# A change to a kernel

A Trainium2 kernel in raw Bass. Each change is traced through the code before it is run; then its result is given, and at the end why.

## The inputs

From the reference program:

~~~python
D_MODEL = 1024
BATCH = 1
SEQ = 2048
DEPTH = 1
DEC_BATCH = 8
DEC_SEQ = 8
PAST_LEN = 2048
PAGE_SIZE = 128
HEAD_DIM = 64
MIX_WIDTH = D_MODEL
A_WIDTH = 3 * MIX_WIDTH // 8
A_HEADS = A_WIDTH // HEAD_DIM
B_WIDTH = 3 * MIX_WIDTH // 8
B_HEADS = B_WIDTH // HEAD_DIM
B_KV_HEADS = B_HEADS // 3
B_KV_WIDTH = B_KV_HEADS * HEAD_DIM
C_WIDTH = MIX_WIDTH - A_WIDTH - B_WIDTH
A_PATTERNS = ((128, 1), (512, 4), (2048, 16))
A_MAX_WINDOW = 2048
B_WINDOW = 128
CONV_WIDTH = 3
FF_DIM = 4 * D_MODEL
NUM_BUCKETS = 32
MAX_DISTANCE = 2048
BLOCK = 128
EPS = 1e-6
SCALE = 1.0 / math.sqrt(HEAD_DIM)
_IN_SIZES = (A_WIDTH, A_WIDTH, A_WIDTH, B_WIDTH, B_KV_WIDTH, B_KV_WIDTH, C_WIDTH, C_WIDTH, C_WIDTH)
IN_WIDTH = sum(_IN_SIZES)
IN_SPLITS = tuple(int(s) for s in np.cumsum(_IN_SIZES)[:-1])
kernel_name = 'hybrid_dilated_swa_conv_decoder_step'
_drawn_inputs = setup_inputs
def setup_inputs(seed: int = 0) -> dict:
    key = jax.random.key(seed)
    ks = jax.random.split(key, 20)
    f32 = jnp.float32
    buf_a = min(A_MAX_WINDOW, PAST_LEN)
    buf_b = min(B_WINDOW, PAST_LEN)
    def nrm(k, shape, s=1.0):
        return s * jax.random.normal(k, shape, f32)
    return {
        'x_prompt': nrm(ks[0], (BATCH, SEQ, D_MODEL)),
        'x_sample': nrm(ks[1], (DEC_BATCH, DEC_SEQ, D_MODEL)),
        'cache_a_k': nrm(ks[2], (DEPTH, DEC_BATCH, buf_a, A_HEADS, HEAD_DIM)),
        'cache_a_v': nrm(ks[3], (DEPTH, DEC_BATCH, buf_a, A_HEADS, HEAD_DIM)),
        'cache_b_k': nrm(ks[4], (DEPTH, DEC_BATCH, buf_b, B_KV_HEADS, HEAD_DIM)),
        'cache_b_v': nrm(ks[5], (DEPTH, DEC_BATCH, buf_b, B_KV_HEADS, HEAD_DIM)),
        'state_conv': nrm(ks[6], (DEPTH, DEC_BATCH, CONV_WIDTH - 1, C_WIDTH)),
        'w_in': nrm(ks[7], (DEPTH, D_MODEL, IN_WIDTH), D_MODEL ** -0.5),
        'w_out': nrm(ks[8], (DEPTH, MIX_WIDTH, D_MODEL), MIX_WIDTH ** -0.5),
        'conv_w': nrm(ks[9], (DEPTH, CONV_WIDTH, C_WIDTH), 0.5),
        'b_sinks': nrm(ks[10], (DEPTH, B_HEADS)),
        'rel_bias': nrm(ks[11], (NUM_BUCKETS, A_HEADS + B_HEADS), 0.5),
        'g_mix_pre': 1.0 + nrm(ks[12], (DEPTH, D_MODEL), 0.1),
        'g_mix_post': 1.0 + nrm(ks[13], (DEPTH, D_MODEL), 0.1),
        'w_up': nrm(ks[14], (DEPTH, D_MODEL, FF_DIM), D_MODEL ** -0.5),
        'w_down': nrm(ks[15], (DEPTH, FF_DIM, D_MODEL), FF_DIM ** -0.5),
        'g_mlp_pre': 1.0 + nrm(ks[16], (DEPTH, D_MODEL), 0.1),
        'g_mlp_post': 1.0 + nrm(ks[17], (DEPTH, D_MODEL), 0.1),
    }
def setup_inputs(seed=0):
    import zlib
    import numpy as np
    out = dict(_drawn_inputs(seed))
    spreads = {}
    factors = {}
    for name, (base, spread) in spreads.items():
        noise = np.random.default_rng([zlib.crc32(name.encode()), seed]).standard_normal(out[name].shape)
        drawn = base * np.exp(spread * noise) if base else spread * noise
        out[name] = __import__('jax').numpy.asarray(drawn.astype(out[name].dtype))
    for name, factor in factors.items():
        out[name] = (out[name] * factor).astype(out[name].dtype)
    return out
~~~

## The kernel

This version passes the check below. Parts that the changes do not touch are left out, as marked.

~~~python
from contextlib import ExitStack
import math
import numpy as np
import concourse.bass as bass
from concourse import mybir
F32 = mybir.dt.float32
F32R = mybir.dt.float32r
ALU = mybir.AluOpType
ACT = mybir.ActivationFunctionType
AX = mybir.AxisListType.X
P = 128
D = 1024
SEQ = 2048
DEC_B, DEC_T = 8, 8
DEC = DEC_B * DEC_T
TOK = SEQ + DEC
TILES = SEQ // P
HD = 64
AH, BH, KVH = 6, 6, 2
# ... lines 20 to 27 left out
DBLK = D // P
FF = 4 * D
EPS = 1e-6
SCALE = HD ** -0.5
# ... lines 32 to 41 left out
class Phase:
# ... lines 43 to 56 left out
    def sem(self, name):
        self.semaphores.append(self.nc.alloc_semaphore(f"{self.name}_{name}"))
# ... lines 59 to 69 left out
        self.phase = ph
# ... lines 71 to 79 left out
    to = out[:, 0:(rows - DEC_T) * width].rearrange("b (x n) -> b x n", x=pieces)
# ... lines 81 to 87 left out
def project(nc, d, handed):
# ... lines 89 to 92 left out
    NG = len(COLS)
# ... lines 94 to 104 left out
    STAGES = ((0, EARLY_TILES), (EARLY_TILES, XT))
# ... lines 106 to 134 left out
    with Phase(nc, "pj", handed.phase) as ph:
# ... lines 136 to 259 left out
        def _(sp):
# ... lines 261 to 292 left out
            def spread_rstd(stage):
                first, last = STAGES[stage]
# ... lines 295 to 341 left out
        def _(pool):
# ... lines 343 to 364 left out
            def sum_weights(n):
# ... lines 366 to 368 left out
                nc.gpsimd.tensor_tensor(at[:, 1, :], at[:, 3, :], at[:, 1, :], ALU.subtract).then_inc(summed, 1)
# ... lines 370 to 372 left out
                nc.gpsimd.tensor_tensor(at[:, 2:4, :], at[:, 2:4, :], at[:, 0:1, :].to_broadcast([P, 2, D // 2]),
                                        ALU.subtract).then_inc(summed, 1)
# ... lines 375 to 388 left out
        def _(pe):
# ... lines 390 to 438 left out
            def turn_rstd(stage):
                first, last = STAGES[stage]
# ... lines 441 to 443 left out
                pe.transpose(rstd_ps(stage)[0:last - first, 0:P], rstd[:, first:last], ident[:, :]).then_inc(rstd_turned, 1)
# ... lines 445 to 489 left out
        def _(act):
# ... lines 491 to 511 left out
            def root(first, last):
                act.wait_ge(act_squared, ACT_SQUARES)
                act.wait_ge(dve_squared, last - ACT_SQUARES)
                nc.scalar.activation(rms[:, first:last], mean[:, first:last], ACT.Sqrt, bias=eps[:]).then_inc(rms_ready, 1)
# ... lines 516 to 534 left out
            def copy_rstd(stage):
                first, last = STAGES[stage]
                act.wait_ge(rstd_turned, stage + 1)
                nc.scalar.copy(rstd_rows[0:last - first, stage, :], rstd_ps(stage)[0:last - first, 0:P]).then_inc(rstd_copied, 1)
# ... lines 539 to 592 left out
        def _(dve):
# ... lines 594 to 598 left out
            nc.vector.tensor_copy(gain[:], acc[3][:, 64:64 + DBLK]).then_inc(gain_ready, 1)
# ... lines 600 to 608 left out
            def invert(stage, first, last):
                dve.wait_ge(rms_ready, stage + 1)
                nc.vector.reciprocal(rstd[:, first:last], rms[:, first:last]).then_inc(rstd_ready, 1)
            def lo_tile(t):
                n = rows_of(t)
                for half in range(2):
# ... lines 615 to 618 left out
                    nc.vector.tensor_tensor(h_lo[at], src[:, :, 0:n], f32(h_hi[at]), ALU.subtract).then_inc(lo_ready, 1)
            def split_lo(i):
                dve.wait_ge(w_hi_ready, i + 1)
                nc.vector.tensor_tensor(w_lo[:, i % 2, :, :], w[:, i % 2, :, :], f32(w_hi[:, i % 2, :, :]),
                                        ALU.subtract).then_inc(w_lo_ready, 1)
# ... lines 624 to 711 left out
def attend(nc, d, keep, early, handed):
# ... lines 713 to 718 left out
        kind, h = HEADS[t]
# ... lines 720 to 724 left out
    JOBS = [(t, "near") if part == 0 else (t, "far") for t in range(len(HEADS))
# ... lines 726 to 728 left out
        kind, h = HEADS[t]
# ... lines 730 to 735 left out
        at = r * GROUPS * P
        return dict(out=4 * g + r, queries=slice(at + g * P, at + (g + 1) * P), keys=slice(at, at + (g + 1) * P), n=(g + 1) * P,
                    values=[4 * b + r for b in range(g + 1)])
    NEAR_UNITS = [[near_tile(2 * i), near_tile(2 * i + 1)] for i in range(TILES // 2)]
    FAR_UNITS = ([[far_tile(0, r) for r in range(4)]] + [[far_tile(1, r), far_tile(1, r + 1)] for r in (0, 2)] +
                 [[far_tile(g, r)] for g in (2, 3) for r in range(4)])
    UNITS = [(j, u) for j in range(len(JOBS)) for u in (NEAR_UNITS if JOBS[j][1] == "near" else FAR_UNITS)]
# ... lines 743 to 761 left out
    STAGES = 3
    with Phase(nc, "at", early.phase) as ph:
# ... lines 764 to 780 left out
        first = ph.sb("first", [P, 1 + BH])
# ... lines 782 to 852 left out
                    to = bass.AP(d["part"].tensor, at, [[PW, P], [P * PW, TILES], [1, VW + 1]])
# ... lines 854 to 856 left out
                        to = bass.AP(d["part"].tensor, g * 4 * P * PW + at, [[RES * PW, P], [PW, RES], [1, VW + 1]])
# ... lines 858 to 899 left out
        def _(pool):
            pool.wait_ge(handed.acc_ready, handed.products)
            nc.gpsimd.memset(v_near[0][:, :, HD:VW], 1.0).then_inc(ones_ready, 1)
            def split(x):
# ... lines 904 to 909 left out
                if what == "q":
# ... lines 911 to 914 left out
                    nc.gpsimd.tensor_tensor(q2[HD:P, t % 2, :], from_raw[HD:P, :], f32(q2[HD:P, t % 2, :]),
                                            ALU.subtract).then_inc(raw_used, 1)
                    pool.wait_ge(raw_used, splits_through(x))
                else:
# ... lines 919 to 923 left out
                    nc.gpsimd.tensor_tensor(k_lo[:, k % 2, :], from_raw, f32(k_hi[:, k % 2, :]),
                                            ALU.subtract).then_inc(raw_used, 1)
# ... lines 926 to 1020 left out
        def _(act):
            act.dma_start(first[:, 1:], d["b_sinks"].partition_broadcast(P)).then_inc(sink_in, 16)
# ... lines 1023 to 1047 left out
        def _(dve):
            nc.vector.memset(first[:, 0:1], -MASKED).then_inc(first_ready, 1)
            dve.wait_ge(sink_in, 16)
            nc.vector.tensor_scalar(first[:, 1:], first[:, 1:], -1.0, None, ALU.mult).then_inc(first_ready, 1)
            def split_start(i):
                x, c = PIECES[i]
                dve.wait_ge(hi_ready, i + 1)
                if x == 0:
                    nc.vector.tensor_tensor(k_lo[:, 0, c], handed.raws[:, 0, c], f32(k_hi[:, 0, c]), ALU.subtract).then_inc(raw_used, 1)
                else:
                    nc.vector.tensor_tensor(q2[HD:P, 0, c], handed.raws[HD:P, 1, c], f32(q2[HD:P, 0, c]), ALU.subtract).then_inc(raw_used, 1)
# ... lines 1059 to 1113 left out
class MergeInputs:
    def __init__(self, ph, handed):
        self.phase, self.ident = ph, handed.ident
# ... lines 1117 to 1120 left out
        self.part = ph.sb("part", [P, PART_SLOTS, NP, PART_W])
# ... lines 1122 to 1144 left out
        cols = tile[:].rearrange("p j c -> p (j c)") if name != "part" else tile[:].rearrange("p s n e -> p (s n e)")
# ... lines 1146 to 1156 left out
    def part_of(self, t):
        if t < PROMPT_TILES:
            flat = self.y[:].rearrange("p j c -> p (j c)")[:, t * NP * PART_W:(t + 1) * NP * PART_W]
            return flat.rearrange("p (n e) -> p n e", e=PART_W)
        return self.part[:, t % PART_SLOTS, :, :]
# ... lines 1162 to 1165 left out
    def mixed(self, g):
        return self.y if g % 2 else self.hx
def load_part(engine, d, m, t):
    if t >= PROMPT_TILES + PART_SLOTS:
        engine.wait_ge(m.merged, 2 * (t - PART_SLOTS + 1))
    engine.dma_start(m.part_of(t), d["part"][t * P:(t + 1) * P, :, :]).then_inc(m.part_sem(t), 16)
def load_conv(engine, d, m, g, j, t0, n):
    to = m.mixed(g)[:, j, AW + BW:AW + BW + 2 * n].rearrange("p (c t) -> p c t", c=2)
    engine.dma_start(to, d["oct"].rearrange("c p t -> p c t")[:, :, t0:t0 + n]).then_inc(m.conv_in[g], 16)
def load_out_weights(engine, d, m, n):
    half, k = divmod(n, 4)
# ... lines 1177 to 1184 left out
def merge_difference(pool, nc, m, t):
# ... lines 1186 to 1191 left out
    nc.gpsimd.tensor_tensor(m.share[:, t, 0:2 * AH].rearrange("p (a h) -> p a h", a=2),
                            m.top[:, t, :].unsqueeze(1).to_broadcast([P, 2, AH]),
                            least[:, 0:2 * AH].rearrange("p (a h) -> p a h", a=2), ALU.subtract).then_inc(m.differed, 1)
# ... lines 1195 to 1211 left out
    share, inverse, part = m.share[:, t, :], m.total[:, t, :], m.part_of(t)
# ... lines 1213 to 1225 left out
def out_and_mlp(nc, d, early):
    SPANS = ((0, 512), (512, 512), (1024, 512), (1536, 576))
    NG = len(SPANS)
    GT = max(n for _, n in SPANS)
    FB = FF // P
    PARTS = 8
    PF = FB // PARTS
    HALF = D // 2
    DF = 2
    PD = DBLK // DF
    OPS = 2 * PD
# ... lines 1237 to 1239 left out
    PAIRS = PROMPT_TILES // 2
    HT = PAIRS * P
    assert NG * PARTS == 4 * DEC_B and MT == ML_TILES and PF == 2 * DF and RAW == 3
    MIX_BLOCKS = (AW + BW) // P
    SAMPLES = MIX_BLOCKS
    LAST = PARTS - 1
    H_AT = (2, 3, 4, 5, 6)
    LEADS = (1, 3)
    assert SPANS[-1][0] + SPANS[-1][1] == TOK and DF * HALF == DBLK * P
    P1, P7, P2, P6, P5, P4, P3 = range(7)
    PRODUCTS = 7
    ONTO = {P2: P1, P3: P5, P4: P7}
    SLOT = (0, 1, 2, 3, 4, 7, 5)
    TOP, LEFT = {P1: 0, P2: DF, P3: DF}, {P1: 0, P2: 0, P3: HALF}
# ... lines 1254 to 1260 stand in the diff
        return 1 if PAIRS <= j < PROMPT_TILES else 0
    def half_of(j, late):
        c = early_half(j) != late
        return slice(c * HALF, (c + 1) * HALF)
    def tiles(g):
        return [(j * P, min(P, SPANS[g][1] - j * P)) for j in range(-(-SPANS[g][1] // P))]
    def has_samples(g):
        return len(tiles(g)) > PROMPT_TILES
    def chunks(g):
        n = SPANS[g][1]
        return [(0, n)] if n <= 512 else [(0, HT), (HT, n - HT)]
    def steps():
        def ops(g):
            return [("op", g, 0, i) for i in range(OPS)]
# ... lines 1275 to 1278 left out
        for step in ops(0):
            yield step
            for k in turns.get(step[3], ()):
                yield "turn", 1, 0, k
        yield "conv", 1, 0, 0
        for step in ops(1):
            yield step
            if 3 <= step[3] < 3 + len(tiles(0)):
                yield "h", 0, 0, step[3] - 3
# ... lines 1288 to 1294 stand in the diff
                for i in range(PRODUCTS):
# ... lines 1296 to 1302 stand in the diff
                            yield "turn", g + 1, 0, k
                        if i == P3:
                            yield "conv", g + 1, 0, 0
                    if part == LAST and g + 1 < NG and i in H_AT[0:len(tiles(g + 1))]:
                        yield "h", g + 1, 0, H_AT.index(i)
    STEPS = list(steps())
    UNITS = [step for step in STEPS if step[0] in ("op", "up", "down")]
    UNIT_OF = {step: n for n, step in enumerate(UNITS)}
    NU = len(UNITS)
    def part_of(step):
        return step[1] * PARTS + step[2]
    def banks_of(step):
        kind, g, part, i = step
        return len(chunks(g)) if kind == "up" else {"turn": 1, "h": 2}.get(kind, 0)
    def sums_of(step):
        kind, g, part, i = step
# ... lines 1319 to 1325 left out
    for step in STEPS:
# ... lines 1327 to 1330 left out
    def sum_at(step, j):
        return FIRST_Q[step] + sums_of(step).index(j)
    BANK, BEFORE = {}, {}
    latest, held = {b: -1 for b in range(Y_BANKS)}, {}
    for step in UNITS:
        kind, g, part, i = step
        for j in sums_of(step):
# ... lines 1338 to 1340 left out
            else:
                bank = min((b for b in latest if b not in held.values()), key=lambda b: latest[b])
                if kind == "down" and i in ONTO.values() and j < PAIRS:
# ... lines 1344 to 1347 left out
    for step in UNITS:
        kind, g, part, i = step
        if kind != "down" and i % 2 == 0:
            LOADS.append((step, (kind, g, part, i + 1)))
        if kind == "down" and i in (P1, P2, P5):
            LOADS.append((step, (kind, g, part, i + 1)))
        if kind == "down" and i == P3:
            LOADS.append((step,))
    for n, load in enumerate(LOADS):
# ... lines 1357 to 1382 stand in the diff
    LAST_RES = len(RES) - MT
    def tile_of(g, j):
# ... lines 1385 to 1398 stand in the diff
        eps = ph.sb("eps", [P, 1])
        gain = ph.sb("gain", [P, D])
        gain_post = ph.sb("gain_post", [P, D])
        gain_pre = ph.sb("gain_pre", [P, D])
        h_hi = ph.sb("h_hi", [P, DBLK, GT], F32R)
        h_lo = ph.sb("h_lo", [P, DBLK, GT], F32R)
        ident, raw, raw_in = early.ident, early.raw, early.raw_in
        w_hi = ph.sb("w_hi", [P, SPLIT, DBLK * P], F32R)
        w_lo = ph.sb("w_lo", [P, SPLIT, DBLK * P], F32R)
        a = ph.sb("a", [P, 2, 2, HT])
        with nc.sbuf_tensor("ml_a_hi_raw", [P, DBLK, GT + DEC], F32) as a_hi_raw:
            pass
        a_hi = ph.sb("a_hi", [P, DBLK, GT + DEC], F32R)
        with nc.sbuf_tensor("ml_a_lo_raw", [P, DBLK, GT - DEC], F32) as a_raw:
            pass
        a_lo = ph.sb("a_lo", [P, DBLK, GT - DEC], F32R)
# ... lines 1415 to 1440 left out
        a_summed = ph.sem("a_summed")
# ... lines 1442 to 1448 left out
        y_added = ph.sem("y_added")
# ... lines 1450 to 1476 left out
        mixed = early.mixed
        y = mixed(NG - 1)
        spare = mixed(NG - 2)
        kept_raw = a_raw[:, KEPT, :]
# ... lines 1481 to 1498 left out
        def wait_hidden(engine, step):
            engine.wait_ge(hidden_done, up_banks(step))
# ... lines 1501 to 1504 left out
        def wait_used(engine, n):
            step = UNITS[n]
            if step[0] == "up":
                engine.wait_ge(filled, FIRST_X[step] + banks_of(step))
            elif sums_of(step):
                engine.wait_ge(y_done, FIRST_Q[step] + len(sums_of(step)))
# ... lines 1511 to 1517 stand in the diff
                engine.wait_ge(w_lo_by_dve, DVE_LOS[n])
            else:
                engine.wait_ge(w_lo_ready, n + 1 - DVE_LOS[n])
# ... lines 1521 to 1525 left out
        def raw_of(n):
            step = UNITS[n]
            load = LOAD_OF[step]
            at, second = raw[:, load % RAW, :], LOADS[load].index(step)
            if step[0] == "up":
                return at.rearrange("p (k m) -> p k m", m=2 * P)[:, :, second * P:(second + 1) * P]
            return at.rearrange("p (k c) -> p k c", c=HALF)[:, second * DF:(second + 1) * DF, :]
        def split_of(part, n):
            return part[:, n % SPLIT, :].rearrange("p (k m) -> p k m", m=P if UNITS[n][0] == "up" else HALF)
# ... lines 1535 to 1537 left out
        def load_res(engine, what, g, j):
            u = RES.index((what, g, j))
            t0, m = tiles(g)[j]
            row = SPANS[g][0] + t0
            if u >= LAST_RES + 2:
                engine.wait_ge(res_used, u - 1 - PART_SLOTS)
            elif u >= 2:
                engine.wait_ge(res_used, u - 1)
            if what == "x":
                frm = xs if row == SEQ else xp[row:row + m, :]
            else:
                c = tile_of(g, j)
                engine.wait_ge(x1_out[c % 4], 16 * (c // 4 + 1))
                frm = d["x1"][row:row + m, :]
            engine.dma_start(res[0:m, u % 2, :], frm).then_inc(res_in[u % 2], 16)
        def store_y(engine, g, j):
            t0, m = tiles(g)[j]
            row = SPANS[g][0] + t0
            engine.wait_ge(res_used, RES.index(("x1", g, j)) + 1)
            engine.dma_start(y_s if row == SEQ else y_p[row:row + m, :], mixed(g)[0:m, j, :]).then_inc(y_out, 16)
# ... lines 1558 to 1587 left out
        def _(sp):
            def load_raw(load):
# ... lines 1590 to 1592 left out
                if kind == "up":
                    sp.dma_start(to.rearrange("p (k m) -> p k m", m=2 * P), up_v[(part * PF + i) // 2]).then_inc(landed, 16)
# ... lines 1595 to 1620 left out
            for place in range(2, 2 + PART_SLOTS):
# ... lines 1622 to 1625 left out
                sp.dma_start(closing_res(place), d["x1"][row:row + m, :]).then_inc(ahead_in[place - 2], 16)
# ... lines 1627 to 1637 left out
        def _(pool):
# ... lines 1639 to 1642 left out
            def add_residual(what, g, j):
                u, m = RES.index((what, g, j)), tiles(g)[j][1]
                at = mixed(g)[0:m, j, :]
                pool.wait_ge(scaled, u + 1)
                pool.wait_ge(res_in[u % 2], 16 * (u // 2 + 1))
                nc.gpsimd.tensor_tensor(at, at, res[0:m, u % 2, :], ALU.add).then_inc(res_used, 1)
            def split_lo(n):
# ... lines 1650 to 1652 left out
                nc.gpsimd.tensor_tensor(split_of(w_lo, n), raw_of(n), f32(split_of(w_hi, n)),
                                        ALU.subtract).then_inc(w_lo_ready, 1)
            def low(at, his, slot, frm):
                pool.wait_ge(a_hi_done, 7 * at + his)
                nc.gpsimd.tensor_tensor(a_lo[:, slot, :], frm, f32(a_hi[:, slot, 0:2 * HT]), ALU.subtract).then_inc(a_lo_done, 1)
            def low_samples(part, stage):
                first, last = ((0, 2), (2, 6))[stage]
                pool.wait_ge(sample_hi, 2 * part + stage + 1)
                nc.gpsimd.tensor_tensor(a_hi[:, first:last, GT:], sample_raw[:, first:last, :], f32(a_hi[:, first:last, GT - DEC:GT]),
                                        ALU.subtract).then_inc(sample_lo, 1)
# ... lines 1663 to 1669 left out
            def gain_second(place):
# ... lines 1671 to 1675 left out
                else:
                    pool.wait_ge(y_added, whole_sum(j) + 1)
# ... lines 1678 to 1680 left out
            for n in range(NU):
                step = UNITS[n]
                kind, g, part, i = step
                at = part_of(step)
                split_lo(n + AHEAD)
                if kind == "up" and i == DF and has_samples(g):
# ... lines 1687 to 1699 stand in the diff
                if step in (("op", 0, 0, 1), ("op", 0, 0, 2)):
                    merge_denominators(pool, nc, early, MERGED_EARLY + step[3] - 1)
                    combine(MERGED_EARLY + step[3] - 1)
                if merge_at(step, 4) is not None:
# ... lines 1704 to 1714 left out
        def _(pe):
# ... lines 1716 to 1758 left out
            def product_op(n):
# ... lines 1760 to 1770 left out
                for j, (t0, m) in enumerate(tiles(g)):
                    q = sum_at(("op", g, part, half * PD + PD - 1), j)
                    if k0 == 0 and BEFORE[q] >= 0:
                        pe.wait_ge(y_added, BEFORE[q] + 1)
# ... lines 1775 to 1803 left out
            def product_samples(step, q, hi, lo):
                both, out = y_ps[BANK[q]][0:2 * DEC, :], y_ps[BANK[q]][0:DEC, :]
                first = SAMPLE_SLOT[step[3]]
# ... lines 1807 to 1810 left out
            def product_down(n):
# ... lines 1812 to 1816 left out
                for j in sums_of(step):
                    q = sum_at(step, j)
                    pe.wait_ge(y_added, BEFORE[q] + 1)
# ... lines 1820 to 1846 left out
        def _(act):
# ... lines 1848 to 1866 left out
            def hi_conv(g):
# ... lines 1868 to 1870 left out
                for c in range(2):
                    col = AW + BW + c * P
                    to = halves(g)[0][:, MIX_BLOCKS + c, 0:PROMPT_TILES * P].rearrange("p (j t) -> p j t", t=P)
                    nc.scalar.copy(to, mixed(g)[:, 0:PROMPT_TILES, col:col + P]).then_inc(conv_hi, 1)
# ... lines 1875 to 1885 left out
            def relu(step):
                kind, g, part, i = step
                at = part_of(step)
                if i == 0 and at:
                    act.wait_ge(a_summed, 4 * at)
# ... lines 1891 to 1912 left out
            def high(slot, frm):
                nc.scalar.copy(a_hi[:, slot, 0:2 * HT], frm).then_inc(a_hi_done, 1)
            def high_samples(part, stage):
                first, last = ((0, 2), (2, 6))[stage]
                nc.scalar.copy(a_hi[:, first:last, GT - DEC:GT], sample_raw[:, first:last, :]).then_inc(sample_hi, 1)
            def rms_of(which, g, j, src):
                v, m = NORMS.index((which, g, j)), tiles(g)[j][1]
                act.wait_ge(squared, v)
                nc.scalar.activation(square[0:m, :], src, ACT.Square, scale=D ** -0.5,
                                     accum_out=sumsq[0:m, v:v + 1]).then_inc(squared, 1)
                act.wait_ge(squared, v + 1)
                nc.scalar.activation(rms[0:m, v:v + 1], sumsq[0:m, v:v + 1], ACT.Sqrt, bias=eps[0:m, :]).then_inc(rms_ready, 1)
            def store_x1(g, j):
                c, (t0, m) = tile_of(g, j), tiles(g)[j]
# ... lines 1927 to 1959 stand in the diff
                kind, g, part, i = step
                at = part_of(step)
                if step == ("turn", 0, 0, 2):
# ... lines 1963 to 1972 left out
                else:
                    split_hi(n + AHEAD)
                    if kind == "up":
                        if i == DF:
                            act.wait_ge(y_done, FIRST_Q[step])
                            wait_hidden(act, ("up", g, part, DF - 1))
                            high(SLOT[P1], a[:, 0, :, :].rearrange("p f t -> p (f t)"))
                            if has_samples(g):
                                high_samples(part, 0)
                            act.wait_ge(a_summed, 4 * at + 1)
                            high(SLOT[P7], a_raw[:, SLOT[P7], :])
                        if i == PF - 1 and has_samples(g):
                            act.wait_ge(sample_lo, 2 * part + 1)
                            nc.scalar.activation(a_hi[:, 6:8, GT - DEC:], f32(a_hi[:, 0:2, GT - DEC:]), ACT.Copy,
# ... lines 1987 to 1995 stand in the diff
                        act.wait_ge(a_summed, 4 * at + 3)
                        high(SLOT[P6], a_raw[:, SLOT[P6], :])
                    if kind == "down" and i == P7:
                        high(SLOT[P5], a_raw[:, SLOT[P5], :])
                        high(SLOT[P4], a_raw[:, SLOT[P4], :])
                    if kind == "down" and i == P2:
                        act.wait_ge(a_summed, 4 * at + 4)
                        high(SLOT[P3], a_raw[:, SLOT[P3], :])
# ... lines 2004 to 2006 left out
                    if kind == "op" and i == PD:
                        load_res(act, "x", g, 0)
                        load_res(act, "x", g, 1)
                    if kind != "up":
                        norms(step)
# ... lines 2012 to 2023 stand in the diff
                                act.wait_ge(early.rows_out, 16 * (DEC_B // 2))
                                act.dma_start(mixed(g + 1)[0:DEC, PROMPT_TILES, 0:AW + BW], d["mix"]).then_inc(mix_in, 16)
                    if kind == "up" and i == PF - 1 and part % 2 == 0:
# ... lines 2027 to 2031 left out
            for place, j in enumerate(CLOSING_ORDER):
# ... lines 2033 to 2036 left out
                else:
                    act.wait_ge(y_added, (closing_sum(P2, j) if j < PAIRS else closing_sum(P5, j - PAIRS)) + 1)
# ... lines 2039 to 2041 left out
            for place, j in enumerate(CLOSING_ORDER):
# ... lines 2043 to 2046 left out
                else:
                    act.wait_ge(y_added, whole_sum(j) + 1)
# ... lines 2049 to 2058 left out
        def _(dve):
            nc.vector.memset(eps[:], EPS).then_inc(eps_ready, 1)
            done = {"steps": 0, "lower": 0}
            def lo_mix(step):
# ... lines 2063 to 2066 left out
                if k == SAMPLES:
                    nc.vector.tensor_tensor(a_hi[:, 0:MIX_BLOCKS, GT:], src[:, 0:MIX_BLOCKS * DEC].rearrange("p (k m) -> p k m", m=DEC),
                                            f32(a_hi[:, 0:MIX_BLOCKS, GT - DEC:GT]), ALU.subtract).then_inc(emptied, 1)
                else:
                    hi, lo = (part[:, k, 0:PROMPT_TILES * P] for part in halves(g))
                    nc.vector.tensor_tensor(lo, src[:, :], f32(hi), ALU.subtract).then_inc(emptied, 1)
            def lo_conv(g):
                hi, lo = halves(g)
                for c in range(2):
# ... lines 2076 to 2078 left out
                    nc.vector.tensor_tensor(lo[at].rearrange("p (j t) -> p j t", t=P), mixed(g)[:, 0:PROMPT_TILES, col:col + P],
                                            f32(hi[at]).rearrange("p (j t) -> p j t", t=P), ALU.subtract).then_inc(conv_lo, 1)
                if has_samples(g):
                    dve.wait_ge(conv_hi, convs_through(g))
                    frm = mixed(g)[:, PROMPT_TILES, AW + BW:AW + BW + 2 * DEC].rearrange("p (c t) -> p c t", c=2)
                    nc.vector.tensor_tensor(a_hi[:, MIX_BLOCKS:, GT:], frm, f32(a_hi[:, MIX_BLOCKS:, GT - DEC:GT]),
                                            ALU.subtract).then_inc(conv_lo, 1)
            def lo_h(step):
                kind, g, part, j = step
                t0, n = tiles(g)[j]
                for half in range(2):
# ... lines 2090 to 2093 left out
                    nc.vector.tensor_tensor(h_lo[at], src, f32(h_hi[at]), ALU.subtract).then_inc(emptied, 1)
            def a_sum(to, one, other, op):
                nc.vector.tensor_tensor(to, one, other, op).then_inc(a_summed, 1)
            def first_sums(step):
                kind, g, part, i = step
                wait_hidden(dve, ("up", g, part, DF - 1))
                a_sum(a_raw[:, SLOT[P7], :].rearrange("p (f t) -> p f t", t=HT), a[:, 0, :, :], a[:, 1, :, :], ALU.subtract)
            def second_sums(step):
                kind, g, part, i = step
                at = part_of(step)
# ... lines 2104 to 2116 stand in the diff
            def split_lo(n):
                if n >= NU or not lo_by_dve(n):
                    return
                dve.wait_ge(w_hi_ready, n + 1)
                nc.vector.tensor_tensor(split_of(w_lo, n), raw_of(n), f32(split_of(w_hi, n)), ALU.subtract).then_inc(w_lo_by_dve, 1)
# ... lines 2122 to 2125 left out
            def add_op(step):
                kind, g, part, i = step
                half = i // PD
                for j in range(len(tiles(g))):
                    m = tiles(g)[j][1]
                    q = sum_at(step, j)
                    to, src = mixed(g)[0:m, j, half * HALF:(half + 1) * HALF], y_ps[BANK[q]]
# ... lines 2133 to 2135 left out
                    if m == DEC:
                        dve.wait_ge(y_added, q)
                        lowered(src[m:2 * m, :])
                        nc.vector.tensor_tensor(to, src[0:m, :], lower[:], ALU.add).then_inc(y_added, 1)
                    else:
                        nc.vector.tensor_copy(to, src[:, :]).then_inc(y_added, 1)
            def add_sum(to, src, fresh):
                if fresh:
                    nc.vector.tensor_copy(to, src).then_inc(y_added, 1)
                else:
                    nc.vector.tensor_tensor(to, src, to, ALU.add).then_inc(y_added, 1)
# ... lines 2147 to 2168 left out
            def share(g):
                dve.wait_ge(y_added, FIRST_Q[("up", g + 1, 0, 0)])
# ... lines 2171 to 2174 left out
            def samples_done(late):
                at = y[:, PROMPT_TILES, half_of(PROMPT_TILES, late)]
                dve.wait_ge(y_added, closing_sum(P3 if late else P2, PROMPT_TILES) + 1)
# ... lines 2178 to 2183 left out
            def scale(which, g, j, to, frm, by):
                v, m = NORMS.index((which, g, j)), tiles(g)[j][1]
# ... lines 2186 to 2188 left out
            def first_norm(g, j):
                m = tiles(g)[j][1]
                at = mixed(g)[0:m, j, :]
                if g == 0 and j == 0:
                    dve.wait_ge(gain_in, 32)
                scale("post", g, j, at, at, gain_post).then_inc(scaled, 1)
            def second_norm(g, j):
                c, m = tile_of(g, j), tiles(g)[j][1]
# ... lines 2197 to 2219 stand in the diff
                dve.wait_ge(first_squared, place + 1)
                nc.vector.tensor_scalar(part, part, EPS, None, ALU.add).then_inc(first_eps, 1)
            def finish_last(place):
# ... lines 2223 to 2225 left out
                first, second = half_of(j, False), half_of(j, True)
# ... lines 2227 to 2231 left out
                nc.vector.scalar_tensor_tensor(y[0:m, j, first], y[0:m, j, first], rstd[0:m, v:v + 1], kept[:, first],
# ... lines 2233 to 2235 left out
            def close():
# ... lines 2237 to 2241 left out
                dve.wait_ge(y_added, closing_sum(P6, 1) + 1)
# ... lines 2243 to 2267 left out
            for step in STEPS:
# ... lines 2269 to 2276 left out
                else:
# ... lines 2278 to 2284 left out
                    if kind == "up":
                        if g and part == 0 and i == 0:
                            share(g - 1)
                        if i == DF:
                            first_sums(step)
                            low(at, 1, SLOT[P1], a[:, 0, :, :].rearrange("p f t -> p (f t)"))
                            low(at, 2, SLOT[P7], a_raw[:, SLOT[P7], :])
                        norms(step)
                        if i == PF - 1:
                            second_sums(step)
                    elif kind == "op" and sums_of(step):
                        add_op(step)
                    elif kind == "down" and not closing:
# ... lines 2298 to 2306 stand in the diff
                        merge_lowest(dve, nc, early, MERGED_EARLY + 1)
                    if step in (("op", 0, 0, 1), ("op", 0, 0, 2)):
                        merge_invert(dve, nc, early, MERGED_EARLY + i - 1)
                    if kind != "up":
                        norms(step)
# ... lines 2312 to 2318 left out
QH = DEC_T * AH
# ... lines 2320 to 2344 left out
    tiles = to[:, 0:KT * AW].rearrange("p (t c) -> p t c", c=AW)
# ... lines 2346 to 2383 left out
    half = slice((h % 2) * HD, (h % 2) * HD + HD)
# ... lines 2385 to 2400 left out
def decode(nc, d, keep, early):
# ... lines 2402 to 2404 left out
    CHUNKS = 4
# ... lines 2406 to 2412 left out
    with Phase(nc, "de", early.phase) as ph:
# ... lines 2414 to 2419 left out
        low = ph.sb("low", [QH, 2, CHUNKS])
# ... lines 2421 to 2603 left out
        def _(act):
# ... lines 2605 to 2612 left out
            def exp(b):
# ... lines 2614 to 2623 left out
                nc.scalar.activation(row, row, ACT.Exp, bias=low[:, s, 3:4], scale=-1.0, accum_out=total[LEFT, s, 1:2]).then_inc(exped, 1)
# ... lines 2625 to 2658 left out
        def _(dve):
            def add_bias(b, i):
# ... lines 2661 to 2667 left out
                nc.vector.tensor_tensor_reduce(prob[:, s, c0:c0 + m], s_ps[CHUNK_BANK[i]][side, 0:m], keep.bias[side, c0:c0 + m], -1.0,
                                               start, ALU.add, ALU.min, low[:, s, i:i + 1]).then_inc(biased, 1)
            def lowest(b):
                dve.wait_ge(biased, CHUNKS * b + 4)
                nc.vector.tensor_reduce(least[:, b % 2:b % 2 + 1], low[:, b % 2, 0:3], AX, ALU.min).then_inc(least_ready, 1)
# ... lines 2673 to 2772 left out
~~~

## The check

Each version is built for the chip and then run in the instruction-level simulator with its race detector on. The run must end, and the outputs must be finite and agree with the reference within bounds. A version can fail by a data race, a semaphore race, a deadlock, NaN or inf, wrong values, a read of memory that it has not written, or a refusal by the build. The simulator fills memory that was never written with NaN and refuses most reads of bytes that still belong to an earlier tile.

## Change 1, to the kernel above

~~~diff
--- before.py
+++ after.py
@@ -1254,7 +1254,7 @@
     SUM = {P6: 0, P7: 1, P4: 2, P5: 3}
     KEPT = 6
     SAMPLE_SLOT = {P1: 0, P2: 2, P3: 4, P7: 6}
-    LO_BY_DVE = (P7, P6, P3)
+    LO_BY_DVE, LO_BY_DVE_LAST = (P7, P6, P3), (P6,)
     BY_DVE, BY_POOL = (P1, P7, P2, P6, P5), (P4, P3)
     CLOSING_ORDER = (2, 3, 4, 0, 1)
     def early_half(j):
@@ -1288,7 +1288,7 @@
         turns = {P6: (0, 1), P4: (2, 3), P3: (4, 5)}
         for g in range(NG):
             for part in range(PARTS):
-                if part == LAST - 1 and g in (1, 2):
+                if part == LAST - 2 and g in (1, 2):
                     yield from ops(g + 1)
                 for i in range(DF if part else 0, PF):
                     yield "up", g, part, i
@@ -1296,7 +1296,7 @@
                     yield "down", g, part, i
                     if part < LAST and i in LEADS:
                         yield "up", g, part + 1, LEADS.index(i)
-                    if part == LAST - 2 and g in (1, 2):
+                    if part == LAST - 3 and g in (1, 2):
                         if i == P2 and has_samples(g + 1):
                             yield "turn", g + 1, 0, SAMPLES
                         for k in turns.get(i, ()):
@@ -1357,26 +1357,41 @@
         LOAD_OF.update({step: n for step in load})
         parts = len(load) if load[0][0] == "down" else 1
         LANDED.append(16 * parts + (LANDED[n - RAW] if n >= RAW else 0))
-    SLOTS = (("up", 0, 2), ("up", 0, 3), ("up", 1, 0), ("down", 0, P5), ("up", 1, 2), ("up", 1, 3), ("down", 1, P7))
-    def slot_unit(g, first, s):
-        kind, part, i = SLOTS[s]
-        return kind, g, first + part, i
-    def chain_unit(g, s):
-        if g == 0:
-            return "op", 1, 0, s
-        return slot_unit(g - 1, 0 if g == 1 else LAST - 1, s)
-    CHAIN = {chain_unit(g, s): (g, s) for g in range(NG) for s in range(len(tiles(g)) + 2)}
-    FINISH = {slot_unit(g + 1, 0, j): (g, j) for g in range(NG - 1) for j in range(len(tiles(g)) + 1)}
-    assert not set(FINISH) & set(CHAIN)
-    def finishes(step):
-        return step in FINISH and FINISH[step][1] < len(tiles(FINISH[step][0]))
+    POST = (("up", 0, 2), ("up", 0, 3), ("up", 1, 0), ("up", 1, 1), ("down", 0, P3))
+    FIRST = (("up", 0, 3), ("up", 1, 0), ("up", 1, 1), ("up", 1, 3), ("up", 2, 0))
+    ADD = (("up", 1, 0), ("down", 0, P5), ("up", 1, 2), ("up", 2, 0), ("down", 1, P5))
+    PRE = (("down", 0, P6), ("down", 0, P3), ("up", 1, 3), ("down", 1, P6), ("down", 1, P3))
+    SECOND = (("up", 1, 1), ("up", 1, 3), ("up", 2, 0), ("up", 2, 1), ("up", 2, 3))
+    END = (("up", 0, 1), ("up", 0, 1), ("up", 0, 2), ("up", 0, 3))
+    SCALE = (("up", 0, 2), ("up", 0, 3), ("up", 0, 3), ("up", 1, 0))
+    END_ADD = (("up", 0, 3), ("up", 1, 0), ("up", 1, 0), ("down", 0, P5))
+    OUT = (("down", 0, P7), ("down", 0, P2), ("down", 0, P6), ("down", 0, P4))
+    def placed(places, late):
+        found = {}
+        for g in range(1, NG):
+            for j in range(len(tiles(g))):
+                kind, part, i = places[j]
+                first = 0 if g == 1 else LAST - 2
+                found.setdefault((kind, g - 1, first + part, i), []).append((g, j))
+        for j in range(len(tiles(0))):
+            found.setdefault(("op", 1, 0, j + late), []).append((0, j))
+        return found
+    def placed_end(places):
+        found = {}
+        for g in range(NG - 1):
+            for j, (kind, part, i) in enumerate(places):
+                found.setdefault((kind, g + 1, part, i), []).append((g, j))
+        return found
+    POST_AT, FIRST_AT, ADD_AT = placed(POST, 0), placed(FIRST, 0), placed(ADD, 0)
+    PRE_AT, SECOND_AT = placed(PRE, 1), placed(SECOND, 2)
+    END_AT, SCALE_AT, END_ADD_AT, OUT_AT = placed_end(END), placed_end(SCALE), placed_end(END_ADD), placed_end(OUT)
     def merge_at(step, phase):
         kind, g, part, i = step
-        if kind != "up" or g not in (1, 2) or part // 2 not in (1, 2):
+        if kind != "up" or g not in (1, 2) or not 1 <= part <= 4:
             return None
         for half in range(2):
-            if PF * (part % 2) + i == 3 * half + phase:
-                return 4 * (g + 1) + 2 * (part // 2 - 1) + half
+            if PF * ((part - 1) % 2) + i == 3 * half + phase:
+                return 4 * (g + 1) + 2 * ((part - 1) // 2) + half
         return None
     RES = [(what, g, j) for what, g in (("x", 0), ("x", 1), ("x1", 0), ("x", 2), ("x1", 1), ("x", 3), ("x1", 2), ("x1", 3))
            for j in (CLOSING_ORDER if (what, g) == ("x1", NG - 1) else range(len(tiles(g))))]
@@ -1385,14 +1400,9 @@
         return sum(len(tiles(y)) for y in range(g)) + j
     NORMS = []
     for step in UNITS:
-        if step in CHAIN:
-            g, s = CHAIN[step]
-            if s < len(tiles(g)):
-                NORMS.append(("post", g, s))
-            if 0 < s <= len(tiles(g)):
-                NORMS.append(("pre", g, s - 1))
-        if finishes(step):
-            NORMS.append(("end", *FINISH[step]))
+        NORMS += [("post", g, j) for g, j in POST_AT.get(step, ())]
+        NORMS += [("pre", g, j) for g, j in PRE_AT.get(step, ())]
+        NORMS += [("end", g, j) for g, j in END_AT.get(step, ())]
     NORMS += [("end", NG - 1, j) for j in CLOSING_ORDER]
     NV = len(NORMS)
     with Phase(nc, "ml", early.phase) as ph:
@@ -1511,7 +1521,8 @@
             else:
                 engine.wait_ge(down_used, FIRST_USED[step] + 1)
         def lo_by_dve(n):
-            return UNITS[n][0] == "down" and UNITS[n][3] in LO_BY_DVE
+            kind, g, part, i = UNITS[n]
+            return kind == "down" and i in (LO_BY_DVE_LAST if part == LAST else LO_BY_DVE)
         DVE_LOS = [sum(lo_by_dve(m) for m in range(n + 1)) for n in range(NU)]
         def wait_lo(engine, n):
             if lo_by_dve(n):
@@ -1687,13 +1698,14 @@
                     low_samples(part, 0)
                 if kind == "down" and i == P1 and has_samples(g):
                     low_samples(part, 1)
+                if kind == "down" and i == P7:
+                    low(at, 6, SLOT[P4], a_raw[:, SLOT[P4], :])
                 if kind == "down" and i == P2:
-                    low(at, 6, SLOT[P4], a_raw[:, SLOT[P4], :])
                     low(at, 7, SLOT[P3], a_raw[:, SLOT[P3], :])
-                if step in CHAIN and CHAIN[step][1] < len(tiles(CHAIN[step][0])):
-                    add_residual("x", *CHAIN[step])
-                if finishes(step):
-                    add_residual("x1", *FINISH[step])
+                for owner, tile in ADD_AT.get(step, ()):
+                    add_residual("x", owner, tile)
+                for owner, tile in END_ADD_AT.get(step, ()):
+                    add_residual("x1", owner, tile)
                 if step == ("op", 0, 0, 0):
                     merge_difference(pool, nc, early, MERGED_EARLY)
                     merge_difference(pool, nc, early, MERGED_EARLY + 1)
@@ -1927,33 +1939,25 @@
                 row = SPANS[g][0] + t0
                 act.wait_ge(res_used, RES.index(("x", g, j)) + 1)
                 act.dma_start(d["x1"][row:row + m, :], mixed(g)[0:m, j, :]).then_inc(x1_out[c % 4], 16)
-            def chain(g, s):
-                n = len(tiles(g))
-                if 1 <= s <= n:
-                    store_x1(g, s - 1)
-                if 1 <= s < n - 1:
-                    load_res(act, "x", g, s + 1)
-                if s < n:
-                    act.wait_ge(y_added, sum_at(("op", g, 0, OPS - 1), s) + 1)
-                    rms_of("post", g, s, mixed(g)[0:tiles(g)[s][1], s, :])
-                if 1 <= s <= n:
-                    rms_of("pre", g, s - 1, mixed(g)[0:tiles(g)[s - 1][1], s - 1, :])
-            def finish(g, j):
-                n = len(tiles(g))
-                if j == 0:
-                    load_res(act, "x1", g, 0)
-                if j + 1 < n:
-                    load_res(act, "x1", g, j + 1)
-                if j < n:
+            def norms(step):
+                for g, j in POST_AT.get(step, ()):
+                    act.wait_ge(y_added, sum_at(("op", g, 0, OPS - 1), j) + 1)
+                    rms_of("post", g, j, mixed(g)[0:tiles(g)[j][1], j, :])
+                for g, j in PRE_AT.get(step, ()):
+                    store_x1(g, j)
+                    if j + 2 < len(tiles(g)):
+                        load_res(act, "x", g, j + 2)
+                    rms_of("pre", g, j, mixed(g)[0:tiles(g)[j][1], j, :])
+                if step[0] == "up" and step[1] and step[2:] == (0, 0):
+                    load_res(act, "x1", step[1] - 1, 0)
+                    load_res(act, "x1", step[1] - 1, 1)
+                for g, j in END_AT.get(step, ()):
                     act.wait_ge(shared_added, PROMPT_TILES * g + j + 1)
                     rms_of("end", g, j, mixed(g)[0:tiles(g)[j][1], j, :])
-                if 0 < j <= n:
-                    store_y(act, g, j - 1)
-            def norms(step):
-                if step in CHAIN:
-                    chain(*CHAIN[step])
-                if step in FINISH:
-                    finish(*FINISH[step])
+                for g, j in OUT_AT.get(step, ()):
+                    store_y(act, g, j)
+                    if j + 2 < len(tiles(g)):
+                        load_res(act, "x1", g, j + 2)
             act.wait_ge(eps_ready, 1)
             n = 0
             for step in STEPS:
@@ -1987,9 +1991,10 @@
                                                  scale=-1.0).then_inc(sample_negated, 1)
                         norms(step)
                         relu(step)
+                        if i == PF - 1:
+                            wait_hidden(act, step)
+                            high(SLOT[P2], kept_raw)
                     if kind == "down" and i == P1:
-                        wait_hidden(act, ("up", g, part, PF - 1))
-                        high(SLOT[P2], kept_raw)
                         if has_samples(g):
                             act.wait_ge(sample_summed, part + 1)
                             high_samples(part, 1)
@@ -2012,12 +2017,12 @@
                     if merge_at(step, 1) is not None:
                         merge_shares(act, nc, early, merge_at(step, 1))
                     if g in (1, 2):
-                        if kind == "up" and part == 1 and i == PF - 1:
+                        if kind == "up" and part == 0 and i == PF - 1:
                             load_part(act, d, early, 4 * (g + 1))
                             load_part(act, d, early, 4 * (g + 1) + 1)
-                        if kind == "down" and part == 3 and i in (P7, P6):
+                        if kind == "down" and part == 2 and i in (P7, P6):
                             load_part(act, d, early, 4 * (g + 1) + 2 + (i == P6))
-                        if kind == "down" and part == 3 and i == P3:
+                        if kind == "down" and part == 2 and i == P3:
                             wait_outs(act, g + 1)
                             load_convs(act, g + 1)
                             if has_samples(g + 1):
@@ -2104,13 +2109,17 @@
                 by_f = [a_raw[:, s, :].rearrange("p (f t) -> p f t", t=HT) for s in range(DBLK)]
                 wait_hidden(dve, step)
                 a_sum(by_f[SLOT[P5]], a[:, 1, :, :], by_f[SLOT[P4]], ALU.add)
+                low(at, 3, SLOT[P2], kept_raw)
                 dve.wait_ge(a_summed, 4 * at + 2)
                 a_sum(by_f[SLOT[P6]], by_f[SLOT[P5]], a[:, 0, :, :], ALU.subtract)
-                dve.wait_ge(a_summed, 4 * at + 3)
-                a_sum(by_f[SLOT[P3]], by_f[KEPT], by_f[SLOT[P6]], ALU.subtract)
                 if has_samples(g):
                     nc.vector.tensor_tensor(sample_raw[:, 4:6, :], sample_raw[:, 0:2, :], sample_raw[:, 2:4, :],
                                             ALU.add).then_inc(sample_summed, 1)
+            def third_sum(step):
+                at = part_of(step)
+                by_f = [a_raw[:, s, :].rearrange("p (f t) -> p f t", t=HT) for s in range(DBLK)]
+                dve.wait_ge(a_summed, 4 * at + 3)
+                a_sum(by_f[SLOT[P3]], by_f[KEPT], by_f[SLOT[P6]], ALU.subtract)
             def low(at, his, slot, frm):
                 dve.wait_ge(a_hi_done, 7 * at + his)
                 nc.vector.tensor_tensor(a_lo[:, slot, :], frm, f32(a_hi[:, slot, 0:2 * HT]), ALU.subtract).then_inc(a_lo_by_dve, 1)
@@ -2197,23 +2206,19 @@
                 dve.wait_ge(x1_out[c % 4], 16 * (c // 4 + 1))
                 at = mixed(g)[0:m, j, :]
                 scale("pre", g, j, at, at, gain_pre).then_inc(h_ready, 1)
-            def chain(g, s):
-                n = len(tiles(g))
-                if s < n:
-                    first_norm(g, s)
-                if s >= 2:
-                    second_norm(g, s - 2)
             def finish(g, j):
                 m = tiles(g)[j][1]
                 at = mixed(g)[0:m, j, :]
                 scale("end", g, j, at, at, gain).then_inc(scaled, 1)
             def norms(step):
-                if step in CHAIN:
-                    chain(*CHAIN[step])
-                if finishes(step):
-                    if FINISH[step] == (0, 0):
+                for g, j in FIRST_AT.get(step, ()):
+                    first_norm(g, j)
+                for g, j in SECOND_AT.get(step, ()):
+                    second_norm(g, j)
+                for g, j in SCALE_AT.get(step, ()):
+                    if (g, j) == (0, 0):
                         dve.wait_ge(const_in, 16)
-                    finish(*FINISH[step])
+                    finish(g, j)
             def add_eps(place):
                 j = CLOSING_ORDER[place]
                 part = first_sum[0:tiles(NG - 1)[j][1], j:j + 1]
@@ -2298,9 +2303,10 @@
                         for j in sums_of(step):
                             add_down(step, j)
                         if i == P1:
-                            low(at, 3, SLOT[P2], kept_raw)
                             low(at, 4, SLOT[P6], a_raw[:, SLOT[P6], :])
+                        if i == P7:
                             low(at, 5, SLOT[P5], a_raw[:, SLOT[P5], :])
+                            third_sum(step)
                     n += 1
                     if step == ("op", 0, 0, 0):
                         merge_lowest(dve, nc, early, MERGED_EARLY)
~~~

### Trace

1. The diff in order:
   - `LO_BY_DVE_LAST` is added; in the last part, P7 and P3 weight lows go to Pool.
   - `ops(g + 1)` and the turns move one part earlier.
   - `SLOTS`/`CHAIN`/`FINISH` become placement tables, and `merge_at` shifts by one part.
   - `NORMS` is rebuilt from three of the tables.
   - `lo_by_dve` reads the part number.
   - Pool's `low(at, 6, ...)` moves from P2 to P7; residual adds use `ADD_AT` and `END_ADD_AT`.
   - ACT's `chain`/`finish` become one `norms`; `high(SLOT[P2], kept_raw)` moves to the last up unit; part and conv loads move a part earlier.
   - DVE: `low(at, 3, ...)` moves into `second_sums`, the P3 sum moves out to `third_sum`, called at P7; `low(at, 5, ...)` also moves to P7; norms use tables.

2. Weight lows. `DVE_LOS` counts `lo_by_dve(m)` over all units, and `wait_lo` uses either `DVE_LOS[n]` or `n + 1 - DVE_LOS[n]`. Both engines use the same predicate, so the two counts still partition the units. In part 7, DVE takes only P6. This closes.

3. Merge positions. `1 <= part <= 4` and `(part - 1) % 2` give part 1 offset 0, part 2 offset 4, and so on. With g = 1, parts 1 and 2 give tiles 8 and 9; parts 3 and 4 give 10 and 11. The part loads now start at part 0 `up 3` and part 2 P7/P6. The first pair precedes part 1, and the second pair precedes part 3. The turns move to part `LAST - 3` = 4, as before one part ahead of the ops at part 5. The order is kept.

4. Norm places. For g = 2, `first = LAST - 2 = 5` and `POST[0]` is `("up", 0, 2)`, giving `("up", 1, 5, 2)`. The ops of g = 2 are yielded before part 5's ups, so they precede it. For tile 0: POST at up 5.2, FIRST at up 5.3, ADD at up 6.0, PRE at P6 of part 5, SECOND at up 6.1. UNITS runs P1, P7, up 6.0, P2, P6, up 6.1, so each stage follows its source. Tile 4 of g = 3 reaches `("up", 2, 3)`, which is part 7's last up and precedes the next group. For g = 0 the places are ops j, j+1 and j+2, with j up to 3, so at most op 5 of 8.

5. Residual slots. Tiles 0 and 1 of x are loaded at `("op", ..., PD)`, and tile j+2 is loaded at PRE of j after `store_x1` waits for `res_used` of j. The slot `u % 2` is free then. End tiles follow the same pattern at OUT, after END_ADD of the same tile: tile 1 is added at up 1.0 and stored at P2, the next unit. For tile 2, the load is at P7, while its Pool add at up 1.0 comes next. No circular wait appears.

6. The high counts. ACT order per part is P1, P7 at `up 2`; P2 at `up 3`; P6 at P1; P5, P4 at P7; P3 at P2. These are `his` 1 to 7. DVE's lows wait for 1, 2, 3, 4, 5, and Pool's for 6 and 7. For part 0: `low(at, 3, ...)` waits for 3, and ACT's P2 high needs only `wait_hidden`, so no cycle. ACT's P6 high needs `a_summed` 3, which DVE issues in `second_sums` after that low. `third_sum` raises `a_summed` to 4, for which ACT waits at P2; it has already issued P5's high, for which DVE waits first. Counts and progress close.

7. The memory under those calls. `ml_a_lo_raw` is `[P, DBLK, GT - DEC]` F32, and its context ends with `pass`; `a_lo = ph.sb("a_lo", [P, DBLK, GT - DEC], F32R)` follows at the same size. The freed bytes are taken again, so `a_raw` and `a_lo` name the same bytes: 8 slots of 512 floats. `low` therefore works in place when source and slot match: `low(at, 4, SLOT[P6], a_raw[:, SLOT[P6], :])` reads slot 3 and overwrites slot 3 with the remainder.

8. Does anything need slot 3 whole after that low? `third_sum` computes `by_f[SLOT[P3]]` = `by_f[KEPT]` - `by_f[SLOT[P6]]`, reading slots 6 and 3. Before the change it stood in `second_sums`, ahead of every P6 low. Now DVE in part 0 runs:
   - `up 3`: slot 4 = P5 sum, slot 2 = low of P2, slot 3 = P6 sum (`a_summed` 3).
   - P1: `low` waits for `a_hi_done` 4 and writes slot 3 = P6 minus its rounded high.
   - P7: `low` of P5 on slot 4, then `third_sum` reads slot 3.

   Slot 3 then holds only the small remainder. Slot 6 is safe, since no low targets it. Parts 3 and 31 repeat this with `at` changed, so the P3 operand is about KEPT instead of KEPT - P6.

9. Is that read ordered behind the low's write? The low raises `a_lo_by_dve`. `third_sum` waits only for `a_summed` 4·at + 3, raised by the P6 sum before the low. The preceding wait, `a_hi_done` 7·at + 5, is met by ACT's P5 high, whose printed path waits for `a_summed`, not for `a_lo_by_dve`. PE's P7 product has no need of P6's low. The Trainium skill's Vector page states that DRAIN does not make a same-engine read-after-write safe and that a semaphore is needed. The sibling sum follows this: `dve.wait_ge(a_summed, 4 * at + 2)` stands before the read of slot 4. `add_down`'s body is left out; a wait there on an add issued after the low could cover the gap, but no printed line shows one.

10. Other DVE neighbours: `low(at, 3, ...)` writes slot 2 from slot 6, whose high is complete by count 3. Pool's P4 low overwrites slot 7 after ACT's P4 high, itself behind `a_summed` 3, so the P5 sum has read slot 7. Both close.

11. Weighing. Two consequences follow from the moved sum: slot 3 is written by the P6 low and read by `third_sum` with no printed wait on that write, and the bytes read are the remainder on every schedule. The race detector meets the unordered pair in the first part, before outputs are compared. If a hidden wait in `add_down` orders them, the P3 product is still wrong in all 32 parts and the outputs are finite but far off. The forecast is a data race first, with wrong values as the alternative.

Verdict before the run: it fails with a data race (chance of passing: 4 in 100).

### Result

The version read memory that it had not written, or went out of bounds.

~~~text
RuntimeError: Attempt to read data for sbuf tensor ml_a_lo_raw (id: 80) accessed memory that's potentially conflicting with
  - ml_a_lo (line 54, 
~~~

## Trying a fix

Step 8 found the fault. The message names a read through `ml_a_lo_raw` meeting bytes of `ml_a_lo`, and is cut after line 54 of that entry. `third_sum` must read slot 3 before the P6 low takes it; calling it first at P1 also keeps it out of `second_sums`.

~~~diff
--- before.py
+++ after.py
@@ -2304,8 +2304,8 @@
                             add_down(step, j)
                         if i == P1:
+                            third_sum(step)
                             low(at, 4, SLOT[P6], a_raw[:, SLOT[P6], :])
                         if i == P7:
                             low(at, 5, SLOT[P5], a_raw[:, SLOT[P5], :])
-                            third_sum(step)
                     n += 1
                     if step == ("op", 0, 0, 0):
~~~

`third_sum` now reads slots 3 and 6 while both hold whole values, and its wait for `a_summed` 4·at + 3 covers the P6 sum. The low counts stay in order, and ACT's waits for 4·at + 4 are met earlier, so no cycle forms. The low overwrites slot 3 behind a read on the same engine, as in the passing kernel. The main risk is a second fault in the moved merges or norm tables that the first one hid. Chance of passing: 76 in 100.

The patched version passed the check.

The run confirms that the placement of `third_sum` was the fault and that no other shows in the check; the patched version was not run on a chip. The patch cures it. It gives up the sum's place at P7: the sum now stands ahead of the P6 low. Moving that low to P7, behind `third_sum` and ahead of the P5 low, is another likely mend, untried.

## Why change 1 failed

The deciding rule is the check's own: most reads of bytes that belong to another tile are refused, this one included. Before the change, `second_sums` issued the P3 sum after the P6 sum and ahead of that part's low of slot 3, so `a_raw` still owned the slot.

A chip would be harmed. Where slot 3 already holds the remainder, the P3 operand becomes KEPT minus a small remainder, and the products are wrong without an error. The Trainium skill's Vector engine page measured that one intervening DVE op removes the stale read. The P5 low stands between the two, so the remainder is the value to expect.

The trace in hindsight. Steps 7 and 8 reached the cause. Step 11 chose the wrong class. It assumed that the race detector would speak first, although step 7 had just found that `a_raw` and `a_lo` name the same bytes, and the check states that most such reads are refused. The write goes to `a_lo[:, slot, :]` and the read comes from `a_raw[:, s, :]`, which settles the class from the printed code. The fallback to wrong values had the same flaw, since the refused read ends the run before any comparison.

Step 11's "on every schedule" conflicts with step 9, which found no wait making the low's write visible; only the issue order is certain. Step 9 also gave the skill page's rule in part: the page names one intervening DVE op, as well as a semaphore, as removing the stale read, and the P5 low is such an op. Steps 3 and 4 overlooked the lead units, for `LEADS` places the first two ups of a part among the downs of the part before. The ops of g = 2 therefore follow ups 5.0 and 5.1, and precede only 5.2 and 5.3. The second load of step 3's second pair, at P6 of part 2, follows up 3.0. Neither slip matters here: the first norm place is up 5.2, and that load is for the tile whose merge phases begin three ups later. The missing wait of step 9 does not arise in the patched version, where slot 3 is read before the low, behind `dve.wait_ge(a_summed, 4 * at + 3)`.

To carry over. When a change moves a read past a write to a buffer that two tensor names share, check which name last wrote the bytes. Most reads through the other name are refused as another tile's data in this simulator, before wrong values can show.
